# A change to a kernel

A Trainium2 kernel in raw Bass. Each change is traced through the code before it is run; then its result is given, and at the end why.

## The inputs

From the reference program:

~~~python
D_MODEL = 1024
BATCH = 1
SEQ = 1024
DEPTH = 1
SSD_HEADS = 8
SSD_HEAD_DIM = 64
SSD_INNER = SSD_HEADS * SSD_HEAD_DIM
SSD_GROUPS = 2
SSD_STATE = 128
SSD_CONV = 4
SSD_CHUNK = 128
SSD_XBC = SSD_INNER + 2 * SSD_GROUPS * SSD_STATE
DT_MIN = 0.001
DT_MAX = 0.1
MLA_HEADS = 8
MLA_NOPE = 64
MLA_ROPE = 32
MLA_QK = MLA_NOPE + MLA_ROPE
MLA_V = 64
MLA_Q_RANK = 256
MLA_KV_RANK = 128
MLA_INNER = MLA_HEADS * MLA_V
ROPE_THETA = 10000.0
ATTN_BLOCK = 128
MAX_POS_OFFSET = 4096
D_MIX = SSD_INNER + MLA_INNER
IN_SPLITS = (SSD_INNER, SSD_XBC, SSD_HEADS, MLA_Q_RANK, MLA_KV_RANK, MLA_ROPE)
D_IN_PROJ = sum(IN_SPLITS)
MOE_GROUPS = 4
MOE_EXPERTS_PER_GROUP = 8
MOE_EXPERTS = MOE_GROUPS * MOE_EXPERTS_PER_GROUP
MOE_TOP_K = 2
MOE_FF = 256
N_MOD = 6
EPS = 1e-6
kernel_name = "hymba_ssd_mla_hmoe_block"
~~~

The reference program's inputs, by name, type and shape:

~~~text
x: float32 [1, 1024, 1024]
c: float32 [1, 1024]
positions: int32 [1, 1024]
ada_w: float32 [1, 1024, 6144]
ada_b: float32 [1, 6144]
pre_norm_mix: float32 [1, 1024]
post_norm_mix: float32 [1, 1024]
pre_norm_ffn: float32 [1, 1024]
post_norm_ffn: float32 [1, 1024]
w_in: float32 [1, 1024, 1960]
conv_w: float32 [1, 4, 1024]
conv_b: float32 [1, 1024]
dt_bias: float32 [1, 8]
a_log: float32 [1, 8]
d_skip: float32 [1, 8]
ssd_norm: float32 [1, 512]
q_norm: float32 [1, 256]
w_uq: float32 [1, 256, 8, 96]
kv_norm: float32 [1, 128]
w_ukv: float32 [1, 128, 8, 128]
mla_out_norm: float32 [1, 512]
w_out: float32 [1, 1024, 1024]
w_group_router: float32 [1, 1024, 4]
b_group_router: float32 [1, 4]
w_expert_router: float32 [1, 1024, 32]
b_expert_router: float32 [1, 4, 8]
w_gate: float32 [1, 32, 1024, 256]
w_up: float32 [1, 32, 1024, 256]
w_down: float32 [1, 32, 256, 1024]
~~~

## The kernel

This version passes the check below. Parts that the changes do not touch are left out, as marked.

~~~python
import math
from contextlib import ExitStack
import numpy as np
import concourse.bass as bass
from concourse import mybir
F32 = mybir.dt.float32
BF16 = mybir.dt.bfloat16
I32 = mybir.dt.int32
ALU = mybir.AluOpType
ACT = mybir.ActivationFunctionType
AX_X = mybir.AxisListType.X
P = 128
# ... lines 13 to 18 left out
def hybrid_block(nc, x, c, positions, ada_w, ada_b, pre_norm_mix, post_norm_mix, pre_norm_ffn,
# ... lines 20 to 22 left out
    _, T, D = x.shape
    NT = T // P
    KC = D // P
# ... lines 26 to 28 left out
    IN_SSD = ssd_norm.shape[1]
# ... lines 30 to 32 left out
    RQ, MH, QK = w_uq.shape[1:]
# ... lines 34 to 39 left out
    QC = RQ // P
    REST = H + RQ + RKV + ROPE
    NG, EPG = b_expert_router.shape[1:]
    E = NG * EPG
    FF = w_gate.shape[3]
    FC = FF // P
    PAD = TAPS - 1
    HALF = 512
# ... lines 48 to 50 left out
    with ctx:
# ... lines 52 to 54 left out
        def keep(name, shape, dt=F32):
# ... lines 56 to 59 left out
        ident = keep("ident", [P, P])
# ... lines 61 to 66 left out
        SPENT = at[0]
# ... lines 68 to 70 left out
        G2 = keep("G2", [P, D])
# ... lines 72 to 76 left out
        FRONT = at[0]
# ... lines 78 to 96 left out
        stat = keep("stat", [P, 8, NT])
        rstd = keep("rstd", [P, 8, NT])
# ... lines 99 to 105 left out
        HT = P // 2
        RING = 6
        NTILE = (E + 2 * T // HT) // 2
        assert 2 * NTILE <= P
        idx_i = keep("idx_i", [P, NTILE], I32)
        dst_i = keep("dst_i", [P, NTILE], I32)
        v_tab = keep("v_tab", [P, 2, NT])
        wts = keep("wts", [P, 2, NT])
        free_i = keep("free_i", [P, E], I32)
        pair_i = keep("pair_i", [P, 2], I32)
        tok_id = keep("tok_id", [P, NT])
        REGION = at[0]
        def place(name, off, shape, dt=F32):
            return nc.alloc_sbuf_tensor_at(name, shape, dt, offset=REGION + off)
        W_IN_B = KC * w_in.shape[2] * 4
        R_A = 0
        R_HT = W_IN_B
        R_X = R_HT + KC * T * 4
        R_Z = R_X + (NCT * (T + PAD) * 4 + 31) // 32 * 32
        R_U = R_Z + NT * IN_SSD * 4
        LAT = REST - H
        R_S = R_U + NT * LAT * 4
        R_END = R_S + 24576
# ... lines 129 to 145 left out
        junk = place("junk", R_END, [P, D])
# ... lines 147 to 189 left out
        y_rows = nc.dram_tensor("y_rows", [2 * T, D], F32).ap()
        x2_rows = nc.dram_tensor("x2_rows", [T, D], F32).ap()
# ... lines 192 to 201 left out
        LANE = HT
        front = lambda name, off, shape: nc.alloc_sbuf_tensor_at(name, shape, F32, offset=FRONT + off)
        logits = front("logits", 0, [P, NT, NG + E])
        both = front("both", 1152, [P, NT, E])
        before = front("before", 2176, [P, NT, E])
        lm, cand = (front(f"lm{i}", 3200 + 128 * i, [P, E]) for i in range(2))
        g_max = front("top0", 3584, [P, NT])
        code = front("code", 3680, [P, 1])
        g_code, g_mask = (front(f"g_code{i}", 3712 + 32 * i, [P, NG]) for i in range(2))
        rev = front("rev", 3776, [P, E])
        rank, high, lane = (front(f"rank{i}", 3904 + 64 * i, [P, 2, NT]) for i in range(3))
        g_ex = front("g_ex", 4096, [P, NT, NG])
# ... lines 214 to 219 stand in the diff
        lane_v = place("lane_v", R_A + 24576, [P, 2, NT - 1, LANE])
        lane_last = place("lane_last", R_A + 86016, [P, 2, LANE])
        h2_diag = place("h2_diag", R_A + 86016 + 2 * LANE * 4, [P, P])
        picked = place("picked", R_S + 20480, [P, 2, NT, E])
        prod = place("prod", R_S + 22528, [P, 2, NT, E])
        half_oh = place("half_oh", R_S + 12288, [P, 2, NT, 2 * NTILE])
# ... lines 226 to 232 stand in the diff
        assert 4 * T <= 2 ** 23 and T & (T - 1) == 0
        HID_BANK = (4, 7)
        assert FF == FC * P and FC == len(HID_BANK)
        W_OFF = [R_A + 32768, R_A + 57344, R_A + 112640, R_A + 88064, R_A, R_A + 137216]
        assert len(W_OFF) == RING and all(o % 32 == 0 for o in W_OFF) and E * 4 == 128
        UNIT = 8
        SLOT = (2 * KC + 4 * FC) * FF // UNIT
        ring = place("ring", R_A, [P, (R_END + 4096) // (4 * UNIT), UNIT])
# ... lines 241 to 268 stand in the diff
            first_copied first_turned first_small ada_row_loaded rows_loaded c_ready ada_step acc_ready mod1_ready mod_rows_ready
            mod_summed sq_done rstd_done xn_done xT_done hT_act hT_dve unit_done unit_act unit_dve z_done z_read
            rest_done rest_read conv_done conv_silu consts_T consts_read angle_done trig_done c_sq_done
            w_up_loaded kpe_step kpe_spread cn_done cT_done cT_read rope_step kn_done kn_act kn_dve qn_done qn_act qn_dve
# ... lines 273 to 275 left out
            ssd_xds ssd_prevd ssd_y ssd_offr fold_pool fold_pe fold_dve w_out_loaded ssd_ysum y_sq_done cat_done catT_done catT_act catT_dve yo_done
            yo_sq y_out x_res_loaded0 x_res_loaded1 x2_done x2_sq h2_half h2_done h2_stored0 h2_stored1 h2T_done
# ... lines 278 to 285 stand in the diff
            first_loaded0 first_loaded1 first_loaded3 first_loaded4 first_loaded5 first_loaded6 first_loaded7 first_copied first_turned
            c_ready ada_step acc_ready mod1_ready mod_rows_ready mod_summed sq_done xn_done xT_done hT_act
# ... lines 288 to 311 left out
        QUAD = NT // 2
# ... lines 313 to 327 left out
        def _(sp):
# ... lines 329 to 368 left out
            for k in range(QC):
                sp.dma_start(uq_nope[:, k, :, :], uq_v[:, k, :, 0:NOPE]).then_inc(S["w_up_loaded"], 16)
                sp.dma_start(uq_pe[:, k, :, :], uq_v[:, k, :, NOPE:]).then_inc(S["w_up_loaded"], 16)
            sp.dma_start(uk_nope[:, :, :], w_ukv[0][:, :, 0:NOPE]).then_inc(S["w_up_loaded"], 16)
            sp.dma_start(uv_w[:, :, :], w_ukv[0][:, :, NOPE:]).then_inc(S["w_up_loaded"], 16)
# ... lines 374 to 377 left out
            for i, t_ in enumerate((G1, B2, A2, G2)):
                sp.dma_start(t_[:, :], rows(mod_out[i // 2, i % 2 * D:(i % 2 + 1) * D])).then_inc(S["ada_row_loaded"], 16)
            sp.wait_ge(S["cn_done"], NT)
# ... lines 381 to 386 stand in the diff
            pool_steps[0] += 1
            if more is None:
                pool.tensor_scalar(rstd[:, q:q + n, t], stat[:, q:q + n, t], EPS, None, ALU.add).then_inc(S["pool_step"], 1)
            else:
                pool.tensor_scalar(rstd[:, q:q + n, t], stat[:, q:q + n, t], more, EPS, ALU.add, ALU.add).then_inc(S["pool_step"], 1)
            pool.wait_ge(S["pool_step"], pool_steps[0])
            pool.tensor_tensor(rstd[:, q:q + n, t], rstd[:, q:q + n, t], minus_half[:, 0:n], ALU.pow)\
                .then_inc(S[done], 1)
        @block.gpsimd
        def _(pool):
            def link(ins):
                pool_steps[0] += 1
                ins.then_inc(S["pool_step"], 1)
# ... lines 400 to 417 left out
            pool.affine_select(out=causal_b[:, :], in_=causal_b[:, :], pattern=[[-1, P]], compare_op=ALU.is_ge,
                               fill=NEG, base=0, channel_multiplier=1).then_inc(S["masks_made"], 1)
# ... lines 420 to 431 left out
            pool.tensor_copy(k_rep[:, :, :, :], k_pe[:, :, :].unsqueeze(2).to_broadcast([P, NT, P // ROPE, ROPE]))\
                .then_inc(S["kpe_spread"], 1)
            pool.wait_ge(S["cn_done"], NT)
            for h in range(1, MH, 2):
# ... lines 436 to 441 stand in the diff
                pool.tensor_copy(kT[h][pe_rows(h), :], kT[h % 2][pe_rows(h), :]).then_inc(S["kpe_copied"], 1)
            f = lambda t: t[:, :, :]
            pool.wait_ge(S["kpe_copied"], MH - 2)
            link(pool.tensor_tensor(f(dt_x), dt_raw[:, :, :], dtb[:, :].unsqueeze(1).to_broadcast([P, NT, H]), ALU.add))
# ... lines 446 to 460 left out
            link(pool.tensor_tensor(f(dt_all), f(dt_r), f(dt_m), ALU.add))
# ... lines 462 to 467 stand in the diff
                link(pool.tensor_tensor(fold[:, :, :], v[:, :].rearrange("p (j k) -> p k j", k=KC), ident[:, :].unsqueeze(1).to_broadcast([P, KC, P]), ALU.mult))
# ... lines 469 to 481 left out
        def _(act):
# ... lines 483 to 486 left out
            def mean_square(t):
# ... lines 488 to 490 left out
                act.activation(junk[:, :], x_in[t][:, :], ACT.Square, scale=D ** -0.5,
                               accum_out=stat[:, 0, t:t + 1]).then_inc(S["sq_done"], 1)
# ... lines 493 to 538 left out
            def latent_T(t):
                act.wait_ge(S["cT_done"], t + 1)
                cols, b = slice(t * P, (t + 1) * P), latent_bank(t)
                for k in range(QC):
                    act.activation(cT[:, k, cols], BANK[b][:, k * P:(k + 1) * P], ACT.Copy, scale=qn_col[:, k:k + 1])
                act.activation(cT[:, QC, cols], BANK[b][:, QC * P:RKC * P], ACT.Copy,
                               scale=kvn_col[:, :]).then_inc(S["cT_read"], 1)
            for t in range(NT):
# ... lines 547 to 555 left out
                act.activation(junk[:, 0:RQ], u2[:, t, 0:RQ], ACT.Square, scale=RQ ** -0.5,
                               accum_out=stat[:, 1, t:t + 1]).then_inc(S["c_sq_done"], 1)
                act.activation(junk[:, RQ:RQ + RKV], u2[:, t, RQ:RQ + RKV], ACT.Square, scale=RKV ** -0.5,
                               accum_out=stat[:, 2, t:t + 1]).then_inc(S["c_sq_done"], 1)
# ... lines 560 to 1103 left out
        ROUND = float(2 ** 23)
        FAR = 1.5 * ROUND
        STEPS = 23
        def gather(pool, n):
            pool.indirect_dma_start(x_g[n % 2][:, :], None, h2_rows,
                                    bass.IndirectOffsetOnAxis(ap=idx_i[:, n:n + 1], axis=0),
                                    bounds_check=T - 1, oob_is_err=False).then_inc(S[f"xg_loaded{n % 2}"], 16)
# ... lines 1111 to 1126 left out
        def out_parts(t):
            lo, hi = sorted(out_banks(t))
# ... lines 1129 to 1131 left out
        with nc.Block() as block:
            @block.sync
            def _(sp):
# ... lines 1135 to 1184 left out
                def landed(e):
                    for part in "wud":
                        sp.wait_ge(S[f"{part}_loaded{e % RING}"], 16 * (e // RING + 1))
                        sp.sem_inc(S[f"{part}_ready"], 1)
                def last_step(e):
                    return sp.value_load(free_i[0:1, e:e + 1], min_val=1, max_val=NTILE)
                for e in range(RING - 2):
# ... lines 1192 to 1200 stand in the diff
                    used = last_step(e - RING)
                    sp.wait_ge(S["gate_done"], used)
                    sp.wait_ge(S["near_gu_act"], used)
                    load_gate(sp, e, r)
                    sp.wait_ge(S["gu_done"], used)
                    sp.wait_ge(S["near_gu_dve"], used)
                    load_up(sp, e, r)
                    sp.wait_ge(S["dn_done"], used)
# ... lines 1209 to 1236 stand in the diff
                    pool.sem_clear(S[name])
                pool.wait_ge(S["cums_exp"], 1)
# ... lines 1239 to 1256 left out
                for t in range(-3, NT):
# ... lines 1258 to 1266 left out
                    if tile(t):
                        inverse_root(pool, 6, t, S["x2_sq"], t + 1, 1, "rstd_x2")
                    if 0 < t + 3 < NT - 1:
                        carried(t + 3)
                for u in range(2):
# ... lines 1272 to 1301 stand in the diff
                pe.wait_ge(S["adt_done"], 1)
# ... lines 1303 to 1306 left out
                pe.matmul(BANK[5][:, 0:NG + E], ones[:, :], fold_r[:, 0, :], start=True, stop=True).then_inc(S["fold_pe"], 1)
                def busy(bank, n):
                    for _ in range(n):
                        pe.matmul(BANK[bank][:, 0:P], ident[:, :], ones[:, :], start=True, stop=True)
# ... lines 1311 to 1544 left out
                def down(n, w):
# ... lines 1546 to 1553 left out
                    for j in range(D // HALF):
                        for k in range(FC):
                            if j == 0 and k:
                                pe.wait_ge(S["th_read"], FC * n + k + 1)
# ... lines 1558 to 1561 left out
                    last.then_inc(S["dn_done"], 1)
                def run(lo, hi):
                    tokens_T(lo, True)
                    tokens_T(lo, False)
                    if lo == 0:
                        pe.wait_ge(S["pairs_made"], 1)
                    nxt = pair(lo)
                    for n in range(lo, hi):
# ... lines 1570 to 1574 left out
                        hidden_T(n)
                        if n + 1 < hi:
# ... lines 1577 to 1593 stand in the diff
                act.activation(dec_in[:, :, :], acs[:, :, :], ACT.Exp)
                act.activation(dec_all[:, :, :], tot[:, :, :], ACT.Exp)
                act.activation(dec_out[:, :, :], dec_out[:, :, :], ACT.Exp).then_inc(S["cums_exp"], 1)
                def b_of(ch):
# ... lines 1598 to 1600 left out
                    act.activation(b_tok[ch % 2][:, :], BANK[1][:, 0:G * P], ACT.Copy).then_inc(S["ssd_b"], 1)
# ... lines 1602 to 1605 left out
                def y_squares(t):
# ... lines 1607 to 1610 left out
                    act.activation(junk[:, 0:INNER], y_mla[:, t, :], ACT.Square, scale=INNER ** -0.5,
                                   accum_out=stat[:, 4, t:t + 1]).then_inc(S["y_sq_done"], 1)
                    act.wait_ge(S["ssd_y"], t + 1)
                    act.wait_ge(S["y_sq_done"], 2 * t + 1)
                    act.activation(junk[:, 0:IN_SSD], zs[:, t, :], ACT.Square, scale=IN_SSD ** -0.5,
                                   accum_out=stat[:, 3, t:t + 1]).then_inc(S["y_sq_done"], 1)
# ... lines 1617 to 1623 left out
                def out_square(t):
# ... lines 1625 to 1628 left out
                    for cols, banked in out_parts(t):
                        last = act.activation(junk[:, cols], banked, ACT.Square, scale=D ** -0.5,
                                              accum_out=stat[:, 1 if cols.start else 5, t:t + 1])
                    last.then_inc(S["yo_sq"], 1)
                def x2_square(t):
# ... lines 1634 to 1636 left out
                    act.activation(junk[:, :], x2[t % 2][:, :], ACT.Square, scale=D ** -0.5,
                                   accum_out=stat[:, 6, t:t + 1]).then_inc(S["x2_sq"], 1)
# ... lines 1639 to 1676 left out
                for j in range(2):
# ... lines 1678 to 1681 left out
                    if j == 0:
                        act.wait_ge(S["h2_sum"], 1)
                        act.wait_ge(S["h2_stored1"], 16 * (NT // 2 - 1))
                        act.activation(h2[1][:, :], PS[:, 6:8, :].rearrange("p a n -> p (a n)"), ACT.Copy).then_inc(S["h2_done"], 1)
                act.wait_ge(S["route_act"], 1)
                act.activation(g_ex[:, :, :], g_ex[:, :, :], ACT.Exp).then_inc(S["router_exp"], 1)
                act.wait_ge(S["route_act"], 2)
                act.activation(e2[:, :], e2[:, :], ACT.Exp).then_inc(S["router_exp"], 1)
# ... lines 1690 to 1711 stand in the diff
                def nearer(n, w, need):
                    act.wait_ge(S["w_ready"], need)
# ... lines 1714 to 1716 left out
                    act.activation(near_gu[:, 0, 0:half], w[:, 0:half], ACT.Copy).then_inc(S["near_half"], 1)
                    act.activation(near_gu[:, 0, half:], w[:, half:2 * half], ACT.Copy).then_inc(S["near_gu_act"], 1)
                    act.wait_ge(S["u_ready"], need)
                    act.sem_inc(S["u_here"], 1)
                def nearer_down(n, w, need):
                    act.wait_ge(S["d_ready"], need)
                    act.sem_inc(S["d_here"], 1)
                    if n:
                        act.wait_ge(S["dn_done"], n)
                    act.activation(near_dn[0][:, :], w[:, 2 * KC * FF + 0 * D:2 * KC * FF + 1 * D], ACT.Copy).then_inc(S["near_dn_act"], 1)
                def run(lo, hi):
                    if lo == 0:
                        act.wait_ge(S["pairs_made"], 1)
                    src = source(lo)
                    nearer(lo, *src)
                    nearer_down(lo, *src)
                    tx(lo)
                    for n in range(lo, hi):
# ... lines 1735 to 1763 stand in the diff
                    step_dve[0] += 1
                    ins.then_inc(S["dve_step"], 1)
# ... lines 1766 to 1776 left out
                dve.tensor_tensor(rb_row[:, :], BANK[5][:, 0:NG + E], rb_row[:, :], ALU.add).then_inc(S["fold_dve"], 1)
# ... lines 1778 to 1818 left out
                def state_of(ch):
                    dve.wait_ge(S["ssd_state"], ch + 1)
                    if ch:
                        dve.wait_ge(S["ssd_prevd"], ch)
                        dve.wait_ge(S["ssd_off"], ch)
                        ins = dve.tensor_tensor(state[:, :], BANK[0], state_d[:, :], ALU.add)
                    else:
                        ins = dve.tensor_copy(state[:, :], BANK[0])
                    ins.then_inc(S["ssd_prev"], 1)
                def y_diag(ch):
                    y = y_part[ch % 2][:, :]
                    dve.wait_ge(S["ssd_diag"], ch + 1)
                    if ch:
                        dve.wait_ge(S["ssd_offr"], ch)
                        ins = dve.tensor_tensor(y, BANK[3], y, ALU.add)
                    else:
                        ins = dve.tensor_copy(y, BANK[3])
# ... lines 1836 to 1880 left out
                def choose(t):
# ... lines 1882 to 1892 left out
                    for j in range(2):
                        ins = dve.tensor_scalar(picked[:, j, t, :], iota_row[:, 0:E], cand[:, j:j + 1], None, ALU.is_equal)
# ... lines 1895 to 2003 left out
                r, hi, lo = (v[:, :, NT - 1] for v in (rank, high, lane))
# ... lines 2005 to 2027 left out
                for u in range(2):
                    ins = dve.tensor_scalar(put_f[u * LANE:(u + 1) * LANE, :], BANK[6][0:LANE, u:2 * NTILE:2], ROUND - 1.0, None, ALU.add)
                link(ins)
                dve.tensor_scalar(idx_i[:, :], put_i[:, :], 1, 2 * T - 1, ALU.logical_shift_right, ALU.bitwise_and).then_inc(S["idx_read"], 1)
                dve.tensor_scalar(dst_i[:, :], put_i[:, :], 4 * T - 1, None, ALU.bitwise_and).then_inc(S["dst_read"], 1)
                dve.tensor_tensor(g_ex[:, :, :], logits[:, :, 0:NG], wide(g_max, NG), ALU.subtract).then_inc(S["route_act"], 1)
                dve.tensor_tensor(e2[:, :], top8[:, :, 1], top8[:, :, 0], ALU.subtract).then_inc(S["route_act"], 1)
                dve.tensor_scalar(free_i[:, :], incl, 1.0, None, ALU.add).then_inc(S["pair_step"], 1)
                for i, o in enumerate(W_OFF):
                    ins = dve.memset(off_row[:, i::RING], float(o // (4 * UNIT)))
# ... lines 2038 to 2045 left out
                dve.wait_ge(S["pair_step"], 1)
                dve.wait_ge(S["x2_stored1"], 16 * NT // 2)
                dve.wait_ge(S["h2_done"], NT)
                dve.tensor_scalar(free_i[:, :], free_i[:, :], 1, None, ALU.logical_shift_right).then_inc(S["pairs_made"], 1)
                dve.wait_ge(S["router_exp"], 2)
                link(dve.tensor_reduce(g_sum[:, :], g_ex[:, :, :], AX_X, ALU.add))
                link(dve.scalar_tensor_tensor(den[:, :], e2[:, :], 1.0, g_sum[:, :], ALU.add, ALU.mult))
                link(dve.reciprocal(wts[:, 0, :], den[:, :]))
                dve.tensor_tensor(wts[:, 1, :], wts[:, 0, :], e2[:, :], ALU.mult)
# ... lines 2055 to 2067 stand in the diff
                        dve.tensor_tensor(hid[b][:, k, :], BANK[3][:, k:FF:FC], hid_s[b][:, k::FC], ALU.mult)\
# ... lines 2069 to 2076 stand in the diff
                def y_of(n):
                    b = n % 2
# ... lines 2079 to 2085 stand in the diff
                        dve.wait_ge(S["gu_done"], n)
                    dve.tensor_copy(near_gu[:, 1, :], w[:, 1 * KC * FF:2 * KC * FF]).then_inc(S["near_gu_dve"], 1)
                def nearer_down(n, w):
                    dve.wait_ge(S["d_here"], n + 1)
                    if n:
                        dve.wait_ge(S["dn_done"], n)
                    dve.tensor_copy(near_dn[1][:, :], w[:, 2 * KC * FF + 1 * D:2 * KC * FF + 2 * D]).then_inc(S["near_dn_dve"], 1)
                def run(lo, hi):
                    if lo == 0:
                        dve.wait_ge(S["pairs_made"], 1)
                    src = slot_of(dve, 2 * lo + 1)
# ... lines 2097 to 2105 stand in the diff
                            tx(n + 1)
                            nearer(n + 1, src)
# ... lines 2108 to 2136 stand in the diff
        "w_expert_router", "b_expert_router", "w_gate", "w_up", "w_down"]
def kernel(**inputs):
# ... lines 2139 to 2148 left out
    shape = inputs["x"].shape
# ... lines 2150 to 2153 left out
~~~

## The check

Each version is built for the chip and then run in the instruction-level simulator with its race detector on. The run must end, and the outputs must be finite and agree with the reference within bounds. A version can fail by a data race, a semaphore race, a deadlock, NaN or inf, wrong values, a read of memory that it has not written, or a refusal by the build. The simulator fills memory that was never written with NaN and refuses most reads of bytes that still belong to an earlier tile.

## Change 1, to the kernel above

~~~diff
--- before.py
+++ after.py
@@ -214,6 +214,17 @@
         g_sum, e2, den = (front(f"den{i}", 4224 + 32 * i, [P, NT]) for i in range(3))
         top8 = front("top8", 4320, [P, NT, 8])
         at8 = nc.alloc_sbuf_tensor_at("at8", [P, 8], mybir.dt.uint32, offset=FRONT + 4576)
+        ext = front("ext", 4096, [P, NT, 2, 4])
+        ext_i = ext.bitcast(I32)
+        second = front("second", 4352, [P, 2, NT])
+        spot = front("spot", 4416, [P, 2, NT])
+        SLOTS = 6
+        WEIGHT, FIRST_AT, OTHER_AT, OUT_ROW = range(4)
+        tab = front("tab", 4480, [P, SLOTS, 4])
+        tab_i = tab.bitcast(I32)
+        half_j = front("half_j", 4576, [P, 2, NT])
+        ext_rows = nc.dram_tensor("ext_rows", [2 * T + 1, 4], F32).ap()
+        zeros = place("zeros", R_U + 4096, [P, D])
         R_RT = R_A + 161792
         R_XG = R_RT + 16384
         lane_oh = place("lane_oh", R_S + 16384, [P, 2, NT, LANE])
@@ -226,7 +237,7 @@
         late = lambda name, i, shape: place(name, R_S + 4096 + 128 * i, shape)
         n_half, base_t, near32, incl, upto, off_row, off_hit = (late(f"late{i}", i, [P, E])[:, :] for i in range(7))
         he_f, off_f = (late(f"he{i}", 7 + i, [P, 1])[:, :] for i in range(2))
-        base_j, half_j = (late(f"base_j{i}", 9 + i, [P, 2, NT]) for i in range(2))
+        base_j = late("base_j", 9, [P, 2, NT])
         put_f = place("put_f", R_S + 4096 + 128 * 11, [P, NTILE])
         put_i = put_f.bitcast(I32)
         SLOT_PARTS = ((0, 0, NT), (1, 0, NT // 2), (1, NT // 2, NT))
@@ -241,28 +252,20 @@
         slots = [ring[:, o // (4 * UNIT):o // (4 * UNIT) + SLOT, :].rearrange("p a b -> p (a b)") for o in W_OFF]
         w_gu = [v[:, 0:2 * KC * FF].rearrange("p (s k f) -> p s k f", s=2, k=KC) for v in slots]
         w_dn = [v[:, 2 * KC * FF:].rearrange("p (k n) -> p k n", k=FC) for v in slots]
-        x_g = [place(f"x_g{i}", R_XG + 4096 * i, [P, D]) for i in range(2)]
-        xg_T = [nc.alloc_sbuf_tensor_at(f"xg_T{i}", [P, KC, P], F32, offset=SPENT + 4096 * i) for i in range(2)]
+        spent = lambda name, off, shape: nc.alloc_sbuf_tensor_at(name, shape, F32, offset=SPENT + off)
+        x_g = 2 * [place("x_g", R_XG, [P, D])]
+        xg_T = 2 * [spent("xg_T", 0, [P, KC, P])]
+        y_o = [spent("y_o0", 4096, [P, D]), place("y_o1", R_A + 83968, [P, D])]
+        x_o = place("x_o", R_XG + 4096, [P, D])
+        x_end = [spent("x_end0", 0, [P, D]), place("x_end1", R_XG, [P, D])]
         y_e = [place(f"y_e{i}", R_A + 24576 + 4096 * i, [P, D]) for i in range(2)]
         near_gu = place("near_gu", R_RT, [P, 2, KC * FF])
         near_dn = [nc.alloc_sbuf_tensor_at(f"near_dn{i}", [P, D], F32, offset=o) for i, o in enumerate((SPENT + 8192, FRONT))]
-        hid_s = [place(f"hid_s{i}", R_A + 81920 + 1024 * i, [P, FF]) for i in range(2)]
-        hid = [place(f"hid{i}", R_A + 83968 + 1024 * i, [P, FC, P]) for i in range(2)]
-        hid_T = [place(f"hid_T{i}", R_A + 86016 + 1024 * i, [P, FC, P]) for i in range(2)]
-        YG_OFF = [R_A + 8192 * i for i in range(NT)]
-        YS_OFF = [R_A + 65536 + 4096 * i for i in range(4)] + [R_S + 4096 * i for i in range(4)]
-        y_g = [place(f"y_g{i}", o, [P, 2, D]) for i, o in enumerate(YG_OFF)]
-        y_sum = [place(f"y_sum{i}", o, [P, D]) for i, o in enumerate(YS_OFF)]
-        PE_TILES = (1, 2, 3, 5, 6, 7)
-        x2_all = place("x2_all", R_A + 88064, [P, NT, D])
-        w_diag = place("w_diag", R_A + 120832, [P, 2 * len(PE_TILES), P])
+        hid_s = 2 * [spent("hid_s", -2048, [P, FF])]
+        hid = 2 * [spent("hid", -1024, [P, FC, P])]
+        hid_T = 2 * [place("hid_T", R_A + 81920, [P, FC, P])]
         PS = ctx.enter_context(nc.psum_tensor("PS", [P, 8, HALF], F32))
         BANK = [PS[:, i, :] for i in range(8)]
-        def on_pe(t):
-            return sum(1 for v in PE_TILES if v < t)
-        def pe_sum(t):
-            n = PE_TILES.index(t) % 4 * 2
-            return PS[:, n:n + 2, :].rearrange("p a n -> p (a n)")
         NAMES = """c_loaded small_loaded masks_made x_loaded0 x_loaded1 x_loaded2 x_loaded3 x_loaded4 x_loaded5 x_loaded6 x_loaded7
             win_x_loaded0 win_x_loaded1 win_x_loaded2 win_x_loaded3 win_rest_loaded ada_loaded0 ada_loaded1 hs_dve win_hi_loaded
             first_loaded0 first_loaded1 first_loaded2 first_loaded3 first_loaded4 first_loaded5 first_loaded6 first_loaded7
@@ -278,8 +281,8 @@
             h2T_act h2T_dve lg_done lg_read w_r_loaded rt_both w_loaded0 w_loaded1 w_loaded2 w_loaded3 w_loaded4 w_loaded5 pool_step dve_step""".split()
         S = {n: sem(n) for n in NAMES}
         LATE = """tx_done tx_act tx_dve gu_done silu_done hid_done th_done th_read dn_done ye_act ye_dve ye_stored0
-            ye_stored1 w_ready tx_half x2_stored0 x2_stored1 x2_back near_half near_gu_act near_gu_dve near_dn_act near_dn_dve pair_step pairs_made xg_loaded0 xg_loaded1 ya_scaled ysum_done ysum_sq o_scaled o_done o_stored yg_loaded0 yg_loaded1 yg_loaded2
-            yg_loaded3 yg_loaded4 yg_loaded5 yg_loaded6 yg_loaded7 moe_stored w_diag ysum_pe
+            ye_stored1 w_ready tx_half x2_stored0 x2_stored1 near_half near_gu_act near_gu_dve near_dn_act near_dn_dve pair_step pairs_made xg_loaded0 xg_loaded1 tab_here0 tab_here1 other_here0 other_here1 x_here0 x_here1 out_stored0 out_stored1
+            fin_sum fin_sq fin_root fin_step fin_done ext_step ext_made ext_stored
             rstd_y rstd_yo rstd_x2 rank_early rev_made gate_done u_loaded0 u_loaded1 u_loaded2 u_loaded3 u_loaded4 u_loaded5
             d_loaded0 d_loaded1 d_loaded2 d_loaded3 d_loaded4 d_loaded5 u_ready d_ready u_here d_here router_exp route_act ranks_done slots_done idx_done idx_read dst_read lanes_made lanes_scaled x2T_half counts_done h2_scaled h2_sum acs_out lgT_done lgT_read rows_here0 rows_here1""".split()
         EARLY = """x_loaded0 x_loaded1 win_x_loaded0 win_rest_loaded ada_loaded0 ada_loaded1 first_loaded2 ada_row_loaded
@@ -381,6 +384,9 @@
             sp.wait_ge(S["kpe_step"], 6)
             sp.dma_start(w_r[:, :, 0:NG], w_group_router[0].rearrange("(p k) n -> p k n", k=KC)).then_inc(S["w_r_loaded"], 16)
             sp.dma_start(w_r[:, :, NG:], w_expert_router[0].rearrange("(p k) n -> p k n", k=KC)).then_inc(S["w_r_loaded"], 16)
+            sp.wait_ge(S["masks_made"], 2)
+            sp.dma_start(y_rows.rearrange("(p a) d -> p a d", p=P), zeros[:, :].unsqueeze(1).to_broadcast([P, 2 * NT, D]))\
+                .then_inc(S["w_up_loaded"], 16)
         pool_steps = [0]
         def inverse_root(pool, q, t, ready, value, n=1, done="rstd_done", more=None):
             pool.wait_ge(ready, value)
@@ -436,6 +442,8 @@
                 pool.memset(qT[h][0:ROPE, :], 0.0)
                 last = pool.memset(kT[h][0:ROPE, :], 0.0)
             last.then_inc(S["pad_zeroed"], 1)
+            pool.memset(zeros[:, :], 0.0).then_inc(S["masks_made"], 1)
+            pool.wait_ge(S["masks_made"], 2)
             pool.wait_ge(S["kpe_act"], NH2)
             pool.wait_ge(S["kpe_dve"], NH2)
             for h in range(2, MH):
@@ -462,6 +470,7 @@
             pool.wait_ge(S["a_exp"], 1)
             link(pool.tensor_tensor(f(adt), f(dt_all), a_row[:, :].unsqueeze(1).to_broadcast([P, NT, H]), ALU.mult))
             pool.tensor_scalar(f(adt), f(adt), -1.0, None, ALU.mult).then_inc(S["adt_done"], 1)
+            pool.wait_ge(S["w_up_loaded"], 16 * (2 * QC + 3))
             pool.wait_ge(S["w_r_loaded"], 32)
             pool.wait_ge(S["ada_row_loaded"], 16 * 4 * (PARTS - 1))
             for i, v in enumerate((B2, A2)):
@@ -1192,9 +1201,12 @@
                     landed(e)
                 sp.wait_ge(S["h2_stored1"], 16 * NT // 2)
                 sp.wait_ge(S["xg_loaded0"], 16)
-                sp.wait_ge(S["xg_loaded1"], 16)
                 load_up(sp, 5, 5)
                 sp.wait_ge(S["pairs_made"], 1)
+                sp.wait_ge(S["ext_made"], 2)
+                sp.dma_start(ext_rows[0:2 * T, :].rearrange("(t p j) k -> p t (j k)", p=P, j=2), ext[:, :, :, :].rearrange("p t j k -> p t (j k)"))\
+                    .then_inc(S["ext_stored"], 16)
+                sp.dma_start(ext_rows[2 * T:, :], tab[0:1, SLOTS - 1, :]).then_inc(S["ext_stored"], 16)
                 for e in range(RING, E):
                     r = e % RING
                     landed(e - 2)
@@ -1209,28 +1221,6 @@
                     load_down(sp, e, r)
                 landed(E - 2)
                 landed(E - 1)
-                used = last_step(E - RING + 2)
-                sp.wait_ge(S["dn_done"], used)
-                for t in range(NT):
-                    sp.dma_start(x2_all[:, t, :], x2_rows[t * P:(t + 1) * P, :]).then_inc(S["x2_back"], 16)
-                def all_scattered(n_done):
-                    for b in range(2):
-                        sp.wait_ge(S[f"ye_stored{b}"], 16 * len(range(b, n_done, 2)))
-                more = sp.snap(last_step(E - 1))
-                with sp.If(more > STEPS):
-                    all_scattered(NTILE)
-                all_scattered(STEPS)
-                for t in range(NT):
-                    sp.dma_start(y_g[t][:, :, :], y_rows[2 * t * P:2 * (t + 1) * P, :].rearrange("(p j) d -> p j d", j=2))\
-                        .then_inc(S[f"yg_loaded{t}"], 16)
-                for t in range(NT - 1):
-                    sp.wait_ge(S["o_done"], t + 1)
-                    sp.dma_start(out[0, t * P:(t + 1) * P, :], y_sum[t][:, :]).then_inc(S["o_stored"], 16)
-                for h in range(D // HALF):
-                    sp.wait_ge(S["o_done"], NT + h)
-                    cols = slice(h * HALF, (h + 1) * HALF)
-                    sp.dma_start(out[0, (NT - 1) * P:, cols], y_sum[NT - 1][:, cols]).then_inc(S["o_stored"], 16)
-                sp.wait_ge(S["o_stored"], 16 * (NT + 1))
             @block.gpsimd
             def _(pool):
                 for name in LATE:
@@ -1272,30 +1262,81 @@
                     pool.wait_ge(S[f"h2_stored{u}"], 16 * NT // 2)
                 pool.wait_ge(S["idx_read"], 1)
                 gather(pool, 0)
-                gather(pool, 1)
+                def counted(name, n):
+                    pool.wait_ge(S[f"{name}{n % 2}"], 16 * (n // 2))
+                def indexed(n, c):
+                    return bass.IndirectOffsetOnAxis(ap=tab_i[:, n % SLOTS, c:c + 1], axis=0)
+                def entries(n):
+                    counted("tab_here", n)
+                    pool.indirect_dma_start(tab[:, n % SLOTS, :], None, ext_rows,
+                                            bass.IndirectOffsetOnAxis(ap=dst_i[:, n:n + 1], axis=0),
+                                            bounds_check=2 * T, oob_is_err=False).then_inc(S[f"tab_here{n % 2}"], 16)
                 def scatter(n):
                     b = n % 2
-                    if n == 0:
-                        pool.wait_ge(S["dst_read"], 1)
+                    counted("tab_here", n + 2)
+                    counted("ye_stored", n)
                     pool.wait_ge(S["ye_act"], n + 1)
                     pool.wait_ge(S["ye_dve"], n + 1)
-                    pool.indirect_dma_start(y_rows, bass.IndirectOffsetOnAxis(ap=dst_i[:, n:n + 1], axis=0),
-                                            y_e[b][:, :], None,
+                    pool.indirect_dma_start(y_rows, indexed(n, FIRST_AT), y_e[b][:, :], None,
                                             bounds_check=2 * T - 1, oob_is_err=False).then_inc(S[f"ye_stored{b}"], 16)
+                def other_rows(n):
+                    counted("ye_stored", n + 1)
+                    counted("ye_stored", n + 2)
+                    counted("other_here", n)
+                    if n >= 2:
+                        pool.wait_ge(S["fin_done"], n - 1)
+                    pool.indirect_dma_start(y_o[n % 2][:, :], None, y_rows, indexed(n, OTHER_AT),
+                                            bounds_check=2 * T - 1, oob_is_err=False).then_inc(S[f"other_here{n % 2}"], 16)
+                def root(n):
+                    inverse_root(pool, 7, n % NT, S["fin_sq"], n + 1, 1, "fin_root")
+                def residual_rows(n, x_of):
+                    counted("x_here", n)
+                    pool.indirect_dma_start(x_of[:, :], None, x2_rows, indexed(n, OUT_ROW),
+                                            bounds_check=T - 1, oob_is_err=False).then_inc(S[f"x_here{n % 2}"], 16)
+                def all_out(n):
+                    counted("out_stored", n + 1)
+                    counted("out_stored", n)
+                def out_rows(n, x_of):
+                    counted("out_stored", n)
+                    pool.wait_ge(S["fin_done"], n + 1)
+                    pool.indirect_dma_start(out[0], indexed(n, OUT_ROW), x_of[:, :], None,
+                                            bounds_check=T - 1, oob_is_err=False).then_inc(S[f"out_stored{n % 2}"], 16)
                 def run(lo, hi):
-                    for n in range(lo, hi):
-                        if n >= 2:
-                            pool.wait_ge(S["tx_done"], n - 1)
-                            gather(pool, n)
-                        if n >= lo + 3:
-                            scatter(n - 3)
-                    for n in range(hi - 3, hi):
-                        scatter(n)
-                    for b in range(2):
-                        pool.wait_ge(S[f"ye_stored{b}"], 16 * len(range(b, hi, 2)))
+                    if lo:
+                        pool.wait_ge(S["tx_done"], lo)
+                        gather(pool, lo)
+                    pool.wait_ge(S["tx_done"], lo + 1)
+                    gather(pool, lo + 1)
+                    pool.wait_ge(S["ext_stored"], 32)
+                    entries(lo)
+                    entries(lo + 1)
+                    for m in range(lo, hi):
+                        if m - 1 >= lo:
+                            scatter(m - 1)
+                        if m - 3 >= lo:
+                            out_rows(m - 3, x_o)
+                        if m - 1 >= lo:
+                            other_rows(m - 1)
+                        if m - 2 >= lo:
+                            root(m - 2)
+                            all_out(m - 2)
+                            residual_rows(m - 2, x_o)
+                        if m + 2 < hi:
+                            pool.wait_ge(S["tx_done"], m + 2)
+                            gather(pool, m + 2)
+                            entries(m + 2)
+                    pool.wait_ge(S["gu_done"], hi)
+                    residual_rows(hi - 2, x_end[0])
+                    residual_rows(hi - 1, x_end[1])
+                    scatter(hi - 1)
+                    other_rows(hi - 1)
+                    out_rows(hi - 3, x_o)
+                    root(hi - 2)
+                    out_rows(hi - 2, x_end[0])
+                    root(hi - 1)
+                    out_rows(hi - 1, x_end[1])
+                    all_out(hi)
                 steps(pool, run)
-                for t in range(NT):
-                    inverse_root(pool, 7, t, S["ysum_sq"], t + 1)
             @block.tensor
             def _(pe):
                 adt_f = adt[:, :, :].rearrange("p t h -> p (t h)")
@@ -1577,17 +1618,6 @@
                             tokens_T(n + 1, False)
                         down(n, now)
                 steps(pe, run)
-                pe.wait_ge(S["w_diag"], 1)
-                busy(7, 44)
-                for n, t in enumerate(PE_TILES):
-                    pe.wait_ge(S[f"yg_loaded{t}"], 16)
-                    if n >= 4:
-                        pe.wait_ge(S["o_scaled"], PE_TILES[n - 4] + 1)
-                    for j in range(D // HALF):
-                        for k in range(2):
-                            last = pe.matmul(BANK[n % 4 * 2 + j], w_diag[:, 2 * n + k, :], y_g[t][:, k, j * HALF:(j + 1) * HALF],
-                                             start=(k == 0), stop=(k == 1))
-                    last.then_inc(S["ysum_pe"], 1)
             @block.scalar
             def _(act):
                 act.wait_ge(S["cums_read"], 3)
@@ -1690,22 +1720,32 @@
                 def tx(n):
                     b = n % 2
                     act.wait_ge(S["tx_half"], n + 1)
-                    if n >= 2:
-                        act.wait_ge(S["gu_done"], n - 1)
+                    if n:
+                        act.wait_ge(S["gu_done"], n)
                     act.activation(xg_T[b][:, 0:KC // 2, :], BANK[0].rearrange("p (k n) -> p k n", n=P), ACT.Copy)\
                         .then_inc(S["tx_act"], 1)
                 def silu(n):
                     b = n % 2
                     act.wait_ge(S["gate_done"], n + 1)
-                    if n >= 2:
-                        act.wait_ge(S["hid_done"], FC * (n - 1))
+                    if n:
+                        act.wait_ge(S["hid_done"], FC * n)
                     act.activation(hid_s[b][:, :], BANK[2][:, 0:FF], ACT.Silu).then_inc(S["silu_done"], 1)
                 def y_of(n):
                     b = n % 2
                     act.wait_ge(S["dn_done"], n + 1)
                     if n >= 2:
                         act.wait_ge(S[f"ye_stored{b}"], 16 * (n // 2))
-                    act.activation(y_e[b][:, 0:HALF], BANK[5], ACT.Copy).then_inc(S["ye_act"], 1)
+                        act.wait_ge(S["fin_sq"], n - 1)
+                    act.wait_ge(S[f"tab_here{b}"], 16 * (n // 2 + 1))
+                    act.activation(y_e[b][:, 0:HALF], BANK[5], ACT.Copy, scale=tab[:, n % SLOTS, WEIGHT:WEIGHT + 1]).then_inc(S["ye_act"], 1)
+                def square(n):
+                    b = n % 2
+                    act.wait_ge(S["fin_sum"], n + 1)
+                    act.wait_ge(S[f"ye_stored{b}"], 16 * (n // 2 + 1))
+                    if n >= NT:
+                        act.wait_ge(S["fin_root"], n - NT + 1)
+                    act.activation(y_e[b][:, :], y_o[b][:, :], ACT.Square, scale=D ** -0.5,
+                                   accum_out=stat[:, 7, n % NT:n % NT + 1]).then_inc(S["fin_sq"], 1)
                 def source(n):
                     w = slot_of(act, 2 * n + 1)
                     return w, act.value_load(pair_i[2 * n + 1:2 * n + 2, 1:2], min_val=1, max_val=E)
@@ -1735,29 +1775,17 @@
                         if n + 1 < hi:
                             src = source(n + 1)
                         silu(n)
+                        if n - 2 >= lo:
+                            square(n - 2)
                         if n + 1 < hi:
                             tx(n + 1)
                             nearer(n + 1, *src)
                         y_of(n)
                         if n + 1 < hi:
                             nearer_down(n + 1, *src)
+                    square(hi - 2)
+                    square(hi - 1)
                 steps(act, run)
-                def scaled(t):
-                    act.wait_ge(S[f"yg_loaded{t}"], 16)
-                    act.activation(y_sum[t][:, :], y_g[t][:, 0, :], ACT.Copy, scale=wts[:, 0, t:t + 1])\
-                        .then_inc(S["ya_scaled"], 1)
-                scaled(0)
-                for t in range(NT):
-                    if t + 1 < NT and t + 1 not in PE_TILES:
-                        scaled(t + 1)
-                    if t in PE_TILES:
-                        act.wait_ge(S["ysum_pe"], PE_TILES.index(t) + 1)
-                    else:
-                        act.wait_ge(S["ysum_done"], t + 1 - on_pe(t))
-                    if t:
-                        act.wait_ge(S["ysum_sq"], t)
-                    act.activation(junk[:, :], pe_sum(t) if t in PE_TILES else y_sum[t][:, :], ACT.Square, scale=D ** -0.5,
-                                   accum_out=stat[:, 7, t:t + 1]).then_inc(S["ysum_sq"], 1)
             @block.vector
             def _(dve):
                 def link(ins):
@@ -2055,13 +2083,13 @@
                 def tx(n):
                     b = n % 2
                     dve.wait_ge(S["tx_done"], n + 1)
-                    if n >= 2:
-                        dve.wait_ge(S["gu_done"], n - 1)
+                    if n:
+                        dve.wait_ge(S["gu_done"], n)
                     dve.tensor_copy(xg_T[b][:, KC // 2:, :], BANK[1].rearrange("p (k n) -> p k n", n=P)).then_inc(S["tx_dve"], 1)
                 def gated(n):
                     b = n % 2
-                    if n >= 2:
-                        dve.wait_ge(S["th_done"], FC * (n - 1))
+                    if n:
+                        dve.wait_ge(S["th_done"], FC * n)
                     dve.wait_ge(S["silu_done"], n + 1)
                     dve.wait_ge(S["gu_done"], n + 1)
                     for k in range(FC):
@@ -2069,8 +2097,8 @@
                             .then_inc(S["hid_done"], 1)
                 def th(n):
                     b = n % 2
-                    if n >= 2:
-                        dve.wait_ge(S["dn_done"], n - 1)
+                    if n:
+                        dve.wait_ge(S["dn_done"], n)
                     for k in range(FC):
                         dve.wait_ge(S["th_done"], FC * n + k + 1)
                         dve.tensor_copy(hid_T[b][:, k, :], BANK[HID_BANK[k]][:, 0:P]).then_inc(S["th_read"], 1)
@@ -2079,7 +2107,39 @@
                     dve.wait_ge(S["dn_done"], n + 1)
                     if n >= 2:
                         dve.wait_ge(S[f"ye_stored{b}"], 16 * (n // 2))
-                    dve.tensor_copy(y_e[b][:, HALF:], BANK[6]).then_inc(S["ye_dve"], 1)
+                        dve.wait_ge(S["fin_sq"], n - 1)
+                    dve.wait_ge(S[f"tab_here{b}"], 16 * (n // 2 + 1))
+                    dve.tensor_scalar(y_e[b][:, HALF:], BANK[6], tab[:, n % SLOTS, WEIGHT:WEIGHT + 1], None, ALU.mult).then_inc(S["ye_dve"], 1)
+                def entry(c):
+                    return ext_i[:, :, :, c].rearrange("p t j -> p j t")
+                def table():
+                    for j in range(2):
+                        ins = dve.tensor_tensor(second[:, j, :], half_j[:, j, :], half_j[:, 1 - j, :], ALU.is_gt)
+                    ins.then_inc(S["ext_step"], 1)
+                    dve.tensor_copy(ext[:, :, :, WEIGHT].rearrange("p t j -> p j t"), wts[:, :, :])
+                    dve.tensor_scalar(tab_i[:, SLOTS - 1, :], tok_id[:, 0:4], 0.0, 8.0 * T, ALU.mult, ALU.add)
+                    dve.tensor_scalar(dst_i[:, :], dst_i[:, :], 2 * T, None, ALU.min).then_inc(S["ext_made"], 1)
+                    dve.wait_ge(S["ext_step"], 1)
+                    dve.scalar_tensor_tensor(spot[:, :, :], second[:, :, :], 4.0 * T, v_tab[:, :, :], ALU.mult, ALU.add).then_inc(S["ext_step"], 1)
+                    for j in range(2):
+                        dve.scalar_tensor_tensor(entry(OUT_ROW)[:, j, :], second[:, 1 - j, :], 4.0 * T, tok_id[:, :], ALU.mult, ALU.add)
+                    dve.wait_ge(S["ext_step"], 2)
+                    dve.tensor_scalar(entry(FIRST_AT), spot[:, :, :], -1.0, None, ALU.add)
+                    for j in range(2):
+                        ins = dve.tensor_scalar(entry(OTHER_AT)[:, j, :], spot[:, 1 - j, :], -1.0, None, ALU.add)
+                    ins.then_inc(S["ext_made"], 1)
+                def summed(n):
+                    b = n % 2
+                    dve.wait_ge(S[f"other_here{b}"], 16 * (n // 2 + 1))
+                    dve.wait_ge(S["ye_act"], n + 1)
+                    dve.tensor_tensor(y_o[b][:, :], y_o[b][:, :], y_e[b][:, :], ALU.add).then_inc(S["fin_sum"], 1)
+                def finished(n, x_of):
+                    y = y_o[n % 2][:, :]
+                    dve.wait_ge(S["fin_root"], n + 1)
+                    dve.scalar_tensor_tensor(y, y, rstd[:, 7, n % NT:n % NT + 1], G2[:, :], ALU.mult, ALU.mult).then_inc(S["fin_step"], 1)
+                    dve.wait_ge(S[f"x_here{n % 2}"], 16 * (n // 2 + 1))
+                    dve.wait_ge(S["fin_step"], n + 1)
+                    dve.tensor_tensor(x_of[:, :], y, x_of[:, :], ALU.add).then_inc(S["fin_done"], 1)
                 def nearer(n, w):
                     dve.wait_ge(S["u_here"], n + 1)
                     if n:
@@ -2097,9 +2157,15 @@
                     nearer(lo, src)
                     nearer_down(lo, src)
                     tx(lo)
+                    if lo == 0:
+                        table()
                     for n in range(lo, hi):
                         if n + 1 < hi:
                             src = slot_of(dve, 2 * n + 3)
+                        if n - 3 >= lo:
+                            finished(n - 3, x_o)
+                        if n - 2 >= lo:
+                            summed(n - 2)
                         gated(n)
                         th(n)
                         if n + 1 < hi:
@@ -2108,29 +2174,12 @@
                         y_of(n)
                         if n + 1 < hi:
                             nearer_down(n + 1, src)
+                    finished(hi - 3, x_o)
+                    summed(hi - 2)
+                    finished(hi - 2, x_end[0])
+                    summed(hi - 1)
+                    finished(hi - 1, x_end[1])
                 steps(dve, run)
-                for n, t in enumerate(PE_TILES):
-                    last = dve.tensor_tensor(w_diag[:, 2 * n:2 * n + 2, :], ident[:, :].unsqueeze(1).to_broadcast([P, 2, P]),
-                                             wts[:, :, t:t + 1].to_broadcast([P, 2, P]), ALU.mult)
-                last.then_inc(S["w_diag"], 1)
-                def summed(t):
-                    dve.wait_ge(S["ya_scaled"], t + 1 - on_pe(t))
-                    dve.scalar_tensor_tensor(y_sum[t][:, :], y_g[t][:, 1, :], wts[:, 1, t:t + 1],
-                                             y_sum[t][:, :], ALU.mult, ALU.add).then_inc(S["ysum_done"], 1)
-                summed(0)
-                for t in range(NT):
-                    if t + 1 < NT and t + 1 not in PE_TILES:
-                        summed(t + 1)
-                    y = y_sum[t][:, :]
-                    dve.wait_ge(S["rstd_done"], 2 * NT + t + 1)
-                    dve.scalar_tensor_tensor(y, pe_sum(t) if t in PE_TILES else y, rstd[:, 7, t:t + 1], G2[:, :], ALU.mult, ALU.mult)\
-                        .then_inc(S["o_scaled"], 1)
-                    dve.wait_ge(S["o_scaled"], t + 1)
-                    if t == 0:
-                        dve.wait_ge(S["x2_back"], 16 * NT)
-                    for h in range(1 if t < NT - 1 else D // HALF):
-                        cols = slice(0, D) if t < NT - 1 else slice(h * HALF, (h + 1) * HALF)
-                        dve.tensor_tensor(y[:, cols], y[:, cols], x2_all[:, t, cols], ALU.add).then_inc(S["o_done"], 1)
 _INS = ["x", "c", "positions", "ada_w", "ada_b", "pre_norm_mix", "post_norm_mix", "pre_norm_ffn",
         "post_norm_ffn", "w_in", "conv_w", "conv_b", "dt_bias", "a_log", "d_skip", "ssd_norm", "q_norm",
         "w_uq", "kv_norm", "w_ukv", "mla_out_norm", "w_out", "w_group_router", "b_group_router",
~~~

### Trace

1. Hunks in order.
- Allocations: `ext`, `second`, `spot`, `tab`, `half_j` at FRONT+4096 to 4640; `ext_rows` in DRAM; `zeros` at R_U+4096.
- `half_j` leaves the late block. `x_g`, `xg_T`, `hid_s`, `hid`, `hid_T` become single buffers; `y_o`, `x_o`, `x_end` are new; final-pass buffers go.
- LATE names: final-pass semaphores out; tab_here, other_here, x_here, out_stored, fin_* and ext_* in.
- SP zeroes `y_rows`, counted on `w_up_loaded`; Pool memsets `zeros`, counted on `masks_made`, and waits for 16 * 7.
- SP stores `ext_rows` and loses its final pass.
- Pool gains entries, other_rows, root, residual_rows and out_rows.
- PE loses its final sum, banks 0 to 7. ACT scales by WEIGHT and squares per step.
- DVE gains `table`, `summed` and `finished`.

2. Sizes. W_IN_B = 8 * 1960 * 4 = 62720. R_X = 95488, R_Z = 128352, R_U = 144736, R_S = 158048, R_END = 182624. R_XG = 178176, so `x_g` is 178176 to 182272 and `x_o` 182272 to 186368. `hid_T` is 81920 to 82944 and `y_o1` 83968 to 88064, between W_OFF 57344 + 24576 = 81920 and 88064. These miss the ring slots.

3. Front overlays. `ext` takes 4096 to 4352 over `g_ex`, `g_sum`, `e2`, `den`; `second` and `spot` reach 4480 and `tab` 4576, over `top8`. `half_j` covers `at8`. ACT's exps are finished by `dve.wait_ge(S["router_exp"], 2)`, and the remaining readers are earlier DVE instructions. `near_dn[1]` ends at FRONT+4096, so it misses `ext`.

4. Is table() ordered inside? `second` is signalled by ext_step 1 before `spot` and OUT_ROW read it; `spot` by ext_step 2 before FIRST_AT and OTHER_AT. The last ext_made increment is last on DVE, so SP's wait for 2 covers the strided writes. `wts[:, 1, :]` is written without a printed increment, but `nearer`, `nearer_down` and `tx` lie between it and the copy into WEIGHT; the Trainium skill's VectorE page says that one intervening op removed the stale read, a measurement, not an ordering rule.

5. Index values. The put line adds ROUND - 1, so `v_tab` is row + 1 and `spot` - 1 is the row, plus 4096 for the later half. With second[j] = 0, FIRST_AT is valid and OTHER_AT is past 2T-1; OUT_ROW is valid only for the later pick, if `tok_id` is the token number (its fill is left out). Idle lanes: 4T-2 is clamped to 2T = 2048, the row copied from `tab[0:1, 5, :]`, all 8192. Every scatter, gather and output index there is out of bounds, and the weight bit pattern is a tiny number. Each output row is written once.

6. Can both picks share a step? Halves 2n and 2n+1 can. other_rows(n) counts ye_stored for n+1 and n+2: for n=0 S0 >= 16, for n=1 S0 >= 16 and S1 >= 16. That includes scatter(n), so the first row has landed.

7. Skipped lanes read old bytes. At n=0 most `y_o` rows are not gathered. `y_o1` lies over hT (62720 to 95488). `x_o` lies over the tail of `prod` (to 182624) and `junk`, whose 4096 bytes ACT writes. `x_g` is over `lane_oh`, `picked` and `prod`. `y_o0` is SPENT+4096, where the lines before `G2` are left out; G1, B2 and A2 fit three 4096-byte slots and are filled by SP. No unwritten byte is shown.

8. First trips. Pool: gather(0), tx_done 1, gather(1), ext_stored 32, entries 0 and 1. m=0: tx_done 2, gather(2). m=1: scatter(0), other_rows(0), gather(3). m=2: scatter(1), other_rows(1), root(0), residual_rows(0), gather(4). DVE at n=2 needs other_here0 = 16, issued at m=1. ACT's square(0) follows silu(2), whose `x_g` came at m=0. DVE at n=3 runs finished(0), needing root(0) and x_here0 from m=2. out_rows(0) is at m=3 after fin_done 1. There is no cycle.

9. Middle trip m=10: scatter(9), out_rows(7), other_rows(9) with fin_done >= 8, root(8), then all_out(8), counted 9 and 8: outputs through 7 have left `x_o` before residual_rows(8). entries(12) reuses slot 0, last used by out_rows(6), which all_out(8) covers. stat column 0 at n=8 waits fin_root 1. `y_e` is rewritten after fin_sq n-1.

10. Tail, hi=23: residual_rows(21) goes into `x_end0` and (22) into `x_end1` after gu_done 23, so `xg_T` and `x_g` are dead. finished(20) needs root(20), issued at m=22; other_rows(22) waits fin_done 21, which is finished(20). all_out(23) asks S0 >= 192 (12 even) and S1 >= 176 (11 odd). A second run starts `tx(23)` only after gather(23), which Pool issues behind all_out. That closes the alias.

11. Single buffers. ACT `tx` and DVE `tx` wait gu_done n; `silu` waits hid_done 2n; `gated` waits th_done 2n; `th` waits dn_done n. Each names the last reader of the sole copy. `hid_s` and `hid` sit below SPENT; the tensors there are left out.

12. Does zeroing race the scatters? Pool waits `16 * (2 * QC + 3)` = 112, and the loads give 6 * 16 = 96, so all have landed. Could a consumer's wait for 96 be met by the zero DMA's increments? SP orders that DMA behind cn_done, kpe_step 6 and masks_made 2, none of which visibly follows the up-projection loads. The 96-waiter and some SP lines are left out, so this remains open. `masks_made` 2 follows the first increment on Pool.

13. Does `zeros` overwrite live u2? Pool memsets after cn_done NT and k_rep. If the normalised latents stayed in u2, PE's transposes would still read there; the writer of cn is left out. Pool's and SP's existing cn_done waits suit space released at cn_done, which suggests a separate buffer but does not prove it.

14. DRAM. Scatter(n+1) may overlap other_rows(n) in `y_rows`; their rows differ, since the latter reads rows already stored. x2 rows are read after the pairs_made chain. Semaphores: 18 names removed, 16 added.

15. Weighing: indices, buffers and loops close. The open doubts are the shared `w_up_loaded` count and the `zeros` location, both resting on unseen lines. The riskiest new access is residual_rows into the shared `x_o`, closed by `all_out(m - 2)`. A pass is the forecast, with a semaphore or data race around the zeroing next.

Verdict before the run: it passes the check (chance of passing: 64 in 100).

### Result

The version failed with a data race.

~~~text
RaceCondition: Single-core race (core 0)
READ(wts_93) without proper synchronization with prior op WRITE(wts_93) which is DVE instruction #722, but this READ is only synchronized with DVE instructions through #721.
Prior Instruction I-16054 : DVE TensorTensor wait:S[dve_step]>=165 out=[dt.float32@wts_93_set+8:[[16, 128], [1, 8]]] in=[dt.float32@wts_93_set:[[16, 128], [1, 8]], dt.float32@den1_240_set:[[8, 128], [1, 8]]] op=AluOpType.mult 
Current Instruction I-16097 : DVE TensorCopy out=[dt.float32@ext_244_set:[[64, 128], [4, 2], [8, 8]]] in=[dt.float32@wts_93_set:[[16, 128], [1, 16]]] 
~~~

## Trying a fix

Step 4 met this pair and let it pass. DVE instruction #722, I-16054, writes `wts[:, 1, :]` at `wts_93_set+8` after waiting for `dve_step` 165, but carries no increment of its own. In `table()`, I-16097 copies both halves of `wts` into the WEIGHT column of `ext`. DVE's knowledge of itself ends at #721, the linked reciprocal, and the instructions between the two give no completion wait. That copy is the line of the change that sets the race off: `scaled` and `summed`, among the readers it replaces, came much later. A repair must make DVE wait for #722 before the copy. Wrapping the write in `link` does so without moving any `ext_step` count, and it also orders #722's read of `e2` before `ext` is written over those bytes. The other same-engine reads printed in `table()` wait on `ext_step` or follow linked writes.

~~~diff
--- before.py
+++ after.py
@@ -2080,5 +2080,5 @@
                 link(dve.scalar_tensor_tensor(den[:, :], e2[:, :], 1.0, g_sum[:, :], ALU.add, ALU.mult))
                 link(dve.reciprocal(wts[:, 0, :], den[:, :]))
-                dve.tensor_tensor(wts[:, 1, :], wts[:, 0, :], e2[:, :], ALU.mult)
+                link(dve.tensor_tensor(wts[:, 1, :], wts[:, 0, :], e2[:, :], ALU.mult))
                 def tx(n):
                     b = n % 2
~~~

The write now raises `dve_step`, and `link` likely waits for that count at once, as the wait for 165 in the message suggests, so the copy finds #722 complete. One more count on a private running counter blocks no other engine. The zeroing comes before this point in the program, so its doubts are likely settled. The expert loop has not been reached, however; its single buffers, unseen neighbours below SPENT and skipped lanes could still hide a second fault. Chance of passing: 73 in 100.

The patched version passed the check.

The run confirms that the linked write closes the race and that no further fault shows in the check; it was not run on a chip. The patch cures the fault. "follow linked writes" is false for `dst_i`: its write raises `dst_read`, and later DVE instructions that DVE waits for cover it. That `link` waits at once rests on left-out lines, and the writers of `half_j`, `v_tab` and `tok_id`, which `table()` also reads, are left out too.

## Why change 1 failed

The deciding rule is in the message, and the Trainium skill's page "VectorE: DVE Perf Modes" agrees that queue order is not completion: for the checker, a same-engine read-after-write on DVE needs a wait or an explicit drain. Before the change the readers of `wts`, among them `w_diag`, came after all the expert steps, whose semaphore chains likely covered the write.

Harm on a chip is unclear. The same page measured stale reads between consecutive instructions and found that one intervening instruction removed them; here `nearer`, `nearer_down`, `tx` and the two `second` instructions intervene. That is a measurement, not a guarantee.

The trace in hindsight. Step 4 went wrong. It noted that `wts[:, 1, :]` "is written without a printed increment", then passed on because "`nearer`, `nearer_down` and `tx` lie between it and the copy into WEIGHT". It took intervening instructions for an order while itself calling that "a measurement, not an ordering rule".

The printed lines could have shown the gap. The three instructions before the write go through `link`, which increments `dve_step`; the write does not, and no printed wait before the copy asks for an increment from it or from a later DVE instruction. The wait `dve.wait_ge(S["ext_step"], 1)` stands only after the copy.

The doubts of steps 12 and 13 concern zeroing lines that the patch leaves alone, and the patched version passed the check.

To carry over. When a change moves the first read of a buffer earlier on the same engine, find an increment on its last writer, or on a later compute instruction of that engine (not a nop or `sem_inc`), and a wait for it before the read, or an explicit drain between the two; other instructions in between do not count as an order for the checker.
